# A change to a kernel

A Trainium2 kernel in raw Bass. Each change is traced through the code before it is run; then its result is given, and at the end why.

## The inputs

From the reference program:

~~~python
D_MODEL = 2048
BATCH = 1
SEQ = 256
DEPTH = 1
MEM_LEN = 256
HEAD_DIM = 64
RWKV_WIDTH = D_MODEL // 2
RWKV_HEADS = RWKV_WIDTH // HEAD_DIM
DECAY_LORA = max(32, int(round(1.8 * RWKV_WIDTH ** 0.5 / 32)) * 32)
AAA_LORA = max(32, int(round(1.8 * RWKV_WIDTH ** 0.5 / 32)) * 32)
GATE_LORA = max(32, int(round(0.6 * RWKV_WIDTH ** 0.8 / 32)) * 32)
GN_EPS = 64e-5
SWA_WIDTH = D_MODEL - RWKV_WIDTH
SWA_Q_HEADS = SWA_WIDTH // HEAD_DIM
SWA_KV_HEADS = max(1, SWA_Q_HEADS // 8)
SWA_GROUP = SWA_Q_HEADS // SWA_KV_HEADS
WINDOW = 128
BLOCK = 128
ROPE_THETA = 10000.0
SHIFT_COLS = 3 * RWKV_WIDTH + DECAY_LORA + AAA_LORA + GATE_LORA
SWA_COLS = SWA_WIDTH + 2 * SWA_KV_HEADS * HEAD_DIM
IN_COLS = SHIFT_COLS + SWA_COLS
XATTN_HEADS = 4
XATTN_HEAD_DIM = D_MODEL // XATTN_HEADS
D_FF = ((8 * D_MODEL // 3 + 255) // 256) * 256
RMS_EPS = 1e-6
NEG_INF = -1e30
kernel_name = 'hymba_rwkv7_swa_sink_macaron_layer'
~~~

The reference program's inputs, by name, type and shape:

~~~text
x: float32 [1, 256, 2048]
mem: float32 [1, 256, 2048]
f1_norm: float32 [1, 2048]
f1_gate: float32 [1, 2048, 5632]
f1_up: float32 [1, 2048, 5632]
f1_down: float32 [1, 5632, 2048]
mix_norm: float32 [1, 2048]
w_in: float32 [1, 2048, 4640]
b_in_attn: float32 [1, 1280]
rw_mu: float32 [1, 3360]
rw_w0: float32 [1, 1024]
rw_decay_up: float32 [1, 64, 1024]
rw_a0: float32 [1, 1024]
rw_aaa_up: float32 [1, 64, 1024]
rw_gate_up: float32 [1, 160, 1024]
rw_k_k: float32 [1, 1024]
rw_k_a: float32 [1, 1024]
rw_r_k: float32 [1, 16, 64]
rw_lnx_w: float32 [1, 1024]
rw_lnx_b: float32 [1, 1024]
attn_sinks: float32 [1, 16]
w_out: float32 [1, 2048, 2048]
b_out: float32 [1, 2048]
xa_norm: float32 [1, 2048]
mem_norm: float32 [1, 2048]
w_xq: float32 [1, 2048, 2048]
w_xkv: float32 [1, 2048, 4096]
w_xo: float32 [1, 2048, 2048]
f2_norm: float32 [1, 2048]
f2_gate: float32 [1, 2048, 5632]
f2_up: float32 [1, 2048, 5632]
f2_down: float32 [1, 5632, 2048]
final_norm: float32 [2048]
~~~

## The kernel

This version passes the check below. Parts that the changes do not touch are left out, as marked.

~~~python
from contextlib import ExitStack
import numpy as np
import concourse.bass as bass
from concourse import mybir
F32 = mybir.dt.float32
F32R = mybir.dt.float32r
ALU = mybir.AluOpType
ACT = mybir.ActivationFunctionType
AX_X = mybir.AxisListType.X
P = 128
D = 2048
T = 256
KT = D // P
# ... lines 14 to 18 left out
C = 1024
UN = C // P
# ... lines 21 to 25 left out
L = 64
# ... lines 27 to 29 left out
COLS = 2 * P
# ... lines 31 to 34 left out
STEPS = D_FF // COLS
# ... lines 36 to 105 left out
    def before(self, b, i=0, nb=0):
# ... lines 107 to 121 left out
def build(nc, A, out):
    W, B = Weights(), Blocks()
    full = [True] * 4
    V_UP1, B_UP1 = W.add(full, 2 * STEPS), B.add([0, 1], STEPS)
# ... lines 126 to 136 left out
    V_DOWN2, B_DOWN2 = W.add([True] * 11 + [False], 8), B.add([1, 0], 4)
    X1, MIX, MEM, XA, F2, FINAL = range(6)
    FILL_X, FILL_MIX, FILL_MEM, FILL_XA, FILL_F2 = range(5)
    ctx = ExitStack()
    with ctx:
# ... lines 142 to 144 left out
        def S(name):
            if name not in sems:
                sems[name] = ctx.enter_context(nc.semaphore(name))
            return sems[name]
        def need(eng, i, *names):
            for n in names:
                eng.wait_ge(S(n), i + 1)
# ... lines 152 to 160 left out
        sq = sb("sq", [P, 2, T])
        sqacc = sb("sqacc", [P, T])
        ones = sb("ones", [P, P])
        ident = sb("unit", [P, P])
        ms = sb("ms", [P, T])
        rstd = sb("rstd", [P, T])
        small = sb("small", [P, 152])
# ... lines 168 to 171 left out
        M = sb("M", [P, M_WORDS])
# ... lines 173 to 231 left out
        Yi = xview(1024, UN, P)
        gup = M[:, X0[0]:X0[0] + 2 * C].rearrange("p (a b) -> p a b", b=C)
# ... lines 234 to 238 left out
        Sc = view(512, UN, L)
# ... lines 240 to 244 left out
        KX = view(KT * T, KT, T)
        VX = view(2 * D, 2, D)
# ... lines 247 to 253 left out
        mid = ctx.enter_context(nc.psum_tensor("mid", [P, 4, 512], F32))
        bank = [mid[:, n, :] for n in range(4)]
        b8 = [bk.rearrange("p (u t) -> p u t", t=L) for bk in bank]
        b4 = [bk.rearrange("p (u t) -> p u t", t=P) for bk in bank]
        b2 = [bk.rearrange("p (u t) -> p u t", t=T) for bk in bank]
        two = [mid[:, 2 * n:2 * n + 2, :].rearrange("p b (u t) -> p (b u) t", t=P) for n in range(2)]
        dram_x = nc.dram_tensor("spill_x", (D, T), F32, kind="Internal").ap().rearrange("(t p) n -> p t n", p=P)
        dram_k = nc.dram_tensor("spill_k", (D, T), F32, kind="Internal").ap().rearrange("(t p) n -> p t n", p=P)
        dram_v = nc.dram_tensor("spill_v", (T, D), F32, kind="Internal").ap().rearrange("(t p) n -> p t n", p=P)
# ... lines 263 to 275 left out
        def pc(name, k=0):
            a = PCOL[name] + k
            return par[:, bass.ds(a, 1)] if not isinstance(a, int) else par[:, a:a + 1]
        def plain(eng):
            eng.sem_inc(S("passed"), 1)
        def per_unit(name):
            return par[:, PCOL[name]:PCOL[name] + UN].unsqueeze(2).to_broadcast([P, UN, L])
# ... lines 283 to 290 left out
        def load(sp, v, src, i=0, per=0):
            s, n = v % RING, W.uses(v, i, per)
            if W.count(v) > 1:
                sp.wait_ge(low_ready[s], n - 1)
                if not isinstance(i, int):
                    plain(sp)
            sp.dma_start(raw[:, s, :].rearrange("p (t n) -> p t n", n=src.shape[2]), src).then_inc(raw_landed[s], 16)
        def split_high(act, v, i=0, per=0):
            if W.missing(v):
                return
            s, n = v % RING, W.uses(v, i, per)
            act.wait_ge(raw_landed[s], 16 * n)
            if W.count(v) > 1:
                act.wait_ge(parts_used[s], n - 1)
            act.activation(parts[:, s, :, 0, :], raw[:, s, :].rearrange("p (t n) -> p t n", n=COLS), ACT.Copy)\
               .then_inc(high_ready[s], 1)
        def split_low(dve, v, i=0, per=0):
# ... lines 308 to 311 left out
            dve.tensor_tensor(parts[:, s, :, 1, :], raw[:, s, :].rearrange("p (t n) -> p t n", n=COLS),
                              parts[:, s, :, 0, :].bitcast(F32), ALU.subtract).then_inc(low_ready[s], 1)
        def ahead(split, eng, v, chunks, i=0, per=0):
            for j in range(chunks):
                split(eng, v + j + LEAD, i, per)
# ... lines 317 to 345 left out
        def copy_low(act, b, v_last, i=0, per=0):
            p = B.pair[b]
            act.wait_ge(parts_used[v_last % RING], W.uses(v_last, i, per))
            act.activation(low[:, p, :, :], acc[p][:, :, 1, :], ACT.Copy).then_inc(low_copied, 1)
        def add_low(dve, b, i=0, nb=0):
            p = B.pair[b]
            dve.wait_ge(low_copied, b + 1 + i * nb)
            dve.tensor_tensor(total[:, :, :], acc[p][:, :, 0, :], low[:, p, :, :], ALU.add).then_inc(bank_free[p], 1)
            dve.wait_ge(bank_free[p], 2 + B.before(b, i, nb))
        rb = rstd[:, :].unsqueeze(1).to_broadcast([P, 2, T])
        def fill_act(act, norm, gain, blk, src, fill):
            for e in range(2):
# ... lines 358 to 364 stand in the diff
            plain(act)
            act.activation(sq[:, :, :], src[:, bass.ds(2 * blk, 2), :], ACT.Square).then_inc(S("sq_ready"), 1)
        def fill_dve(dve, gain, blk, src, fill):
            dve.wait_ge(S("xs_high"), 8 * fill + blk + 1)
            for e in range(2):
                k = 2 * blk + e
                m = dve.scalar_tensor_tensor(xs[:, bass.ds(k, 1), 1, :], src[:, bass.ds(k, 1), :], pc(gain, k),
                                             xs[:, bass.ds(k, 1), 0, :].bitcast(F32), ALU.mult, ALU.subtract)
            m.then_inc(S("xs_ready"), 1)
        def filled(fill):
# ... lines 375 to 392 stand in the diff
                for e in range(2):
                    pe.matmul(to[:, 256 + e:257 + e], sqacc[:, e * P:(e + 1) * P], ones[:, 0:1],
                              start=True, stop=True)
            pe.matmul(to[:, 0:T], ones[:, :], sqacc[:, :], start=True, stop=True).then_inc(S("ms_ready"), 1)
        def norm_act(act, norm):
            act.wait_ge(S("ms_eps"), norm + 1)
            if norm == MEM:
                act.activation(small[:, 146:148], small[:, 144:146], ACT.Sqrt)
            act.activation(ms[:, :], ms[:, :], ACT.Sqrt).then_inc(S("root_ready"), 1)
        def norm_dve(dve, norm):
            dve.wait_ge(S("ms_ready"), norm + 1)
            to = bank[2 if norm == MEM else 0]
            if norm == MEM:
                dve.tensor_scalar(small[:, 144:146], to[:, 256:258], RMS_EPS, None, ALU.add)
            dve.tensor_scalar(ms[:, :], to[:, 0:T], RMS_EPS, None, ALU.add).then_inc(S("ms_eps"), 1)
            dve.wait_ge(S("root_ready"), norm + 1)
            if norm == MEM:
                dve.reciprocal(rcol[:, :], small[:, 146:148])
            dve.reciprocal(rstd[:, :], ms[:, :]).then_inc(S("dve_step"), 1)
# ... lines 412 to 415 left out
        def ffn_act(act, ffn, b0, v0, vend):
# ... lines 417 to 421 left out
            def up_part(b, v, step, i=0):
# ... lines 423 to 425 left out
                plain(act)
                act.activation(hs[:, bass.ds(step * 2, 2), 0, :], total[:, :, :], ACT.Copy)\
                   .then_inc(S("hidden_high"), 1)
            gate_part(b0, v0)
            with act.Fori(0, STEPS - 1) as i:
                ahead(split_high, act, v0 + 4, 4, i, 8)
                up_part(b0 + 1, v0 + 4, i, i)
                ahead(split_high, act, v0 + 8, 4, i, 8)
                gate_part(b0 + 2, v0 + 8, i)
            ahead(split_high, act, vend - 4, 4)
            up_part(b0 + 2 * STEPS - 1, vend - 4, STEPS - 1)
        def ffn_dve(dve, ffn, b0, v0, vend):
# ... lines 438 to 440 left out
            def up_part(b, step, i=0):
# ... lines 442 to 451 left out
                dve.tensor_tensor(hs[:, bass.ds(step * 2, 2), 1, :], total[:, :, :],
                                  hs[:, bass.ds(step * 2, 2), 0, :].bitcast(F32), ALU.subtract)\
                   .then_inc(S("hidden_split"), 1)
            gate_part(b0)
            with dve.Fori(0, STEPS - 1) as i:
                own.rounds(i, 2)
                ahead(split_low, dve, v0 + 4, 4, i, 8)
                up_part(b0 + 1, i, i)
                ahead(split_low, dve, v0 + 8, 4, i, 8)
                gate_part(b0 + 2, i)
            own.end(STEPS - 1)
            ahead(split_low, dve, vend - 4, 4)
            up_part(b0 + 2 * STEPS - 1, STEPS - 1)
        def ffn_pe(pe, ffn, b0, v0, vend, norm, fill):
            products(pe, b0, v0, 4, xs, filled(fill))
            norm_pe(pe, norm)
            with pe.Fori(0, STEPS - 1) as i:
# ... lines 469 to 475 left out
        def resid_act(act, res, b, v_last, blk, norm, gain, fill, i=0, per=0):
            copy_low(act, b, v_last, i, per)
            act.wait_ge(S("x_updated"), 8 * res + blk + 1)
            plain(act)
            if fill is None:
# ... lines 481 to 486 stand in the diff
            add_low(dve, b, i, nb)
            xx = x[:, bass.ds(2 * blk, 2), :]
            if bias:
                for e in range(2):
                    xe = x[:, bass.ds(2 * blk + e, 1), :]
                    m = dve.scalar_tensor_tensor(xe, total[:, e:e + 1, :], pc(bias, 2 * blk + e), xe, ALU.add, ALU.add)
# ... lines 493 to 495 left out
            dve.wait_ge(S("x_updated"), 8 * res + blk + 1)
            if fill is not None:
                fill_dve(dve, gain, blk, x, fill)
        @block.sync
        def _(sp):
            def cols(name):
                return A[name].rearrange("(t p) n -> p t n", p=P)
            def piece(w, j, c0):
                return w[:, KC * j:KC * (j + 1), c0:c0 + COLS] if isinstance(c0, int) else \
                    w[:, KC * j:KC * (j + 1), bass.ds(c0, COLS)]
            def ffn(v_up, v_down, pre):
                wg, wu, wd = cols(pre + "_gate"), cols(pre + "_up"), cols(pre + "_down")
                for j in range(8):
                    load(sp, v_up + j, piece((wg, wu)[j // 4], j % 4, 0))
                with sp.Fori(0, STEPS - 1) as i:
                    for j in range(8):
                        load(sp, v_up + 8 + j, piece((wg, wu)[j // 4], j % 4, i * COLS + COLS), i, 8)
                with sp.Fori(0, 8) as i:
                    for j in range(11):
                        load(sp, v_down + j, piece(wd, j, i * COLS), i, 12)
            def square(v, name, c0=0, order=(0, 1, 2, 3)):
                w = cols(name)
                with sp.Fori(0, 8) as i:
                    for j in range(4):
                        load(sp, v + j, piece(w, order[j], i * COLS + c0), i, 4)
            ffn(V_UP1, V_DOWN1, "f1")
            win = cols("w_in")
            for b in range(4):
                for j in range(4):
# ... lines 525 to 531 stand in the diff
                load(sp, V_LORA + j, piece(win, j, LORA_COL))
            for j in range(2):
                load(sp, V_TAIL + j, win[:, 8 * j:8 * j + 8, TAIL_COL:TAIL_COL + P])
            with sp.Fori(0, 12) as i:
                for j in range(4):
                    load(sp, V_RKV + j, piece(win, j, i * COLS), i, 4)
            wkv = cols("w_xkv")
            for j in range(4):
                load(sp, V_MEM + j, piece(wkv, j, 0))
            with sp.Fori(0, TC - 1) as c:
                for m in range(1, 5):
                    for j in range(4):
                        load(sp, V_MEM + 4 * m + j, piece(wkv, j, mem_block(m, c)[1] * COLS), c, 16)
            for m in range(1, 4):
                for j in range(4):
                    load(sp, V_MEM + 4 * m + j, piece(wkv, j, mem_block(m, TC - 1)[1] * COLS), TC - 1, 16)
            square(V_OUT, "w_out", 0, (2, 3, 0, 1))
# ... lines 549 to 556 stand in the diff
        def _(pool):
            pool.memset(small[:, 140:141], 0.0).then_inc(bank_free[0], 1)
            pool.memset(small[:, 141:142], 0.0).then_inc(bank_free[1], 1)
            pool.memset(small[:, 142:143], 0.0).then_inc(S("sq_added"), 1)
            pool.memset(ones[:, :], 1.0 / D).then_inc(S("ones_ready"), 1)
            sum_squares(pool, X1)
            sum_squares(pool, MIX)
# ... lines 564 to 572 stand in the diff
            pool.dma_start(daw[0:64, :], A["rw_decay_up"]).then_inc(S("rw_tables"), 16)
            pool.dma_start(daw[64:128, :], A["rw_aaa_up"]).then_inc(S("rw_tables"), 16)
            pool.wait_ge(S("swa_done"), 4)
            pool.dma_start(dram_q, q_all).then_inc(S("y_spilled"), 16)
            for m in (Bh, Kh, Abd, AakT, Pm):
                pool.memset(m, 0.0).then_inc(S("rw_cleared"), 1)
            for p in range(2):
# ... lines 580 to 590 stand in the diff
                    .then_inc(S("X_pairs"), 1)
                need(pool, c, "X_pairs")
                pool.tensor_tensor(Xi, Xi, ident[:, :].unsqueeze(1).to_broadcast([P, UN, P]), ALU.add)
                for n in range(5):
                    if n:
                        pool.wait_ge(S("P_done"), c * 5 + n)
                    a = rwc["level"][0] + n * P
                    pool.tensor_tensor(Am, Araw, rwt[:, a:a + P].unsqueeze(1).to_broadcast([P, UN, P]), ALU.mult)\
                        .then_inc(S("Am"), 1)
            with pool.Fori(0, TC - 1) as c:
                masks(c)
# ... lines 602 to 608 stand in the diff
            pool.dma_start(x[:, 0:8, :], dram_x[:, 0:8, :]).then_inc(S("x_back"), 16)
            need(pool, 3, "gate_done")
            pool.dma_start(x[:, 8:16, :], dram_x[:, 8:16, :]).then_inc(S("x_back"), 16)
# ... lines 612 to 622 stand in the diff
            if kind == "pe":
                chunk_products(eng, b, v - j % 4, j % 4, 4, xs, None, i, 8, 2)
            elif kind == "act":
                split_high(eng, v + LEAD, i, 8)
                if j % 4 == 3:
                    copy_low(eng, b, v, i, 8)
            else:
                split_low(eng, v + LEAD, i, 8)
                if j % 4 == 3:
                    add_low(eng, b, i, 2)
                    shift_in(eng)
                    for e in range(2):
                        k = i * 4 + 2 * n + e
                        m = eng.scalar_tensor_tensor(rkv[:, bass.ds(k, 1), :], up[:, e:e + 1, :], pc("mu", k),
# ... lines 637 to 644 left out
        def mem_chunk(eng, kind, c, m, j, tiles=range(KC)):
# ... lines 646 to 650 left out
            elif kind == "act":
                split_high(eng, v + j + LEAD, c, 16)
                if j == 3:
                    copy_low(eng, b, v + 3, c, 16)
            else:
                split_low(eng, v + j + LEAD, c, 16)
                if j == 3:
                    add_low(eng, b, c, 4)
                    eng.wait_ge(kv_spilled[odd_one], c * 32 + 16 * (m // 2 + 1))
                    by = rcol[:, :].unsqueeze(2).to_broadcast([P, 2, T]) if by_token else rb
                    eng.tensor_tensor((gate, up)[odd_one][:, :, :], total[:, :, :], by, ALU.mult)\
                       .then_inc(S("kv_out"), 1)
        def mem_store(act, c, m):
            by_token, col = mem_block(m, c)
            act.wait_ge(S("kv_out"), c * 4 + m + 1)
            if by_token:
                dst = dram_v[:, :, bass.ds((col - 8) * COLS, COLS)]
            else:
                dst = dram_k[:, bass.ds(col * 2, 2), :]
            act.dma_start(dst, (gate, up)[m % 2][:, :, :]).then_inc(kv_spilled[m % 2], 16)
        XSCALE = float(D // 4) ** -0.5
        xmax, xneg, xsum, xrec = (small[:, 112 + 4 * n:116 + 4 * n] for n in range(4))
        mx, negm, es, sums, rden = (small[:, 72 + 8 * n:80 + 8 * n] for n in range(5))
        def halves(eng, dst, src, name, mask=None, scale=None):
            for h in range(2):
                rows, co = slice(h * HD, h * HD + HD), slice(h * L, h * L + L)
                if mask is not None:
                    m = eng.tensor_tensor(dst[rows, :, co], src[rows, :, :],
                                          mask[rows, :].unsqueeze(1).to_broadcast([HD, UN, L]), ALU.mult)
                elif scale is not None:
                    m = eng.tensor_tensor(dst[rows, :, co], src[rows, :, :], scale[rows, :, :], ALU.mult)
                elif eng is nc.scalar:
                    m = eng.activation(dst[rows, :, co], src[rows, :, :], ACT.Copy)
                else:
                    m = eng.tensor_copy(dst[rows, :, co], src[rows, :, :])
            if name:
                m.then_inc(S(name), 1)
        def bcast(table):
            return table.unsqueeze(1).to_broadcast([P, UN, L])
        def odd(m, b, e):
            return m.rearrange("p (n two b) -> p n two b", two=2, b=b)[:, :, e, :]
# ... lines 692 to 708 stand in the diff
                for u in range(2):
                    ahead(split_high, act, V_DOWN1 + 12 * u, 12, i, 24)
                    resid_act(act, 0, B_DOWN1 + u, V_DOWN1 + 12 * u + 10, 2 * i + u, MIX, "mix_norm", FILL_MIX, i, 24)
            ahead(split_high, act, V_Q, 4)
            norm_act(act, MIX)
            copy_low(act, B_Q, V_Q + 3)
            for b in range(1, 4):
                ahead(split_high, act, V_Q + 4 * b, 4)
                copy_low(act, B_Q + b, V_Q + 4 * b + 3)
            ahead(split_high, act, V_KV, 4)
            copy_low(act, B_KV, V_KV + 3)
            ahead(split_high, act, V_LORA, 4)
            copy_low(act, B_LORA, V_LORA + 3)
            need(act, 0, "v_turned", "vpad_cleared")
            for g in range(2):
                vp = vpad[:, g, :].rearrange("p (b e n) -> p b e n", b=2, e=2)
                for e in range(2):
                    m = act.activation(vp[:, :, e, e * HD:(e + 1) * HD],
                                       bank[1].rearrange("p (b n) -> p b n", n=P)[:, 0:2, g * HD:(g + 1) * HD],
                                       ACT.Copy)
            m.then_inc(S("vpad_ready"), 1)
            need(act, 0, "k_selected")
            act.activation(kpad, mid[:, 2:4, :].rearrange("p b (u t) -> p (b u) t", t=T), ACT.Copy)\
               .then_inc(S("kpad_ready"), 1)
            ahead(split_high, act, V_TAIL, 4)
            copy_low(act, B_TAIL, V_TAIL + 1)
# ... lines 735 to 741 stand in the diff
                square(act, MEM, i * 2, x)
                rkv_chunk(act, "act", i, 2)
                need(act, i, "sinks_less_max")
                act.activation(es, es, ACT.Exp).then_inc(S("sink_exp"), 1)
                for h in range(4):
                    act.activation(sc[:, h, 0:128], sc[:, h, 0:128], ACT.Exp, bias=negm[:, h:h + 1],
# ... lines 748 to 753 left out
                square(act, MEM, i * 2 + 1, x)
                need(act, i, "probs_turned")
                act.activation(pt, mid[:, 0:3, :].rearrange("p b (u t) -> p (b u) t", t=P), ACT.Copy)\
# ... lines 757 to 759 left out
            def prepare(n, step):
                if step == 0:
                    ts = bass.ds(n * L, L)
                    if not isinstance(n, int):
                        plain(act)
                    act.activation(tzc, lora[:, 0, ts], ACT.Copy).then_inc(S("tz_copied"), 1)
                    need(act, n, "kk_raw")
                    act.activation(t2, kk, ACT.Square).then_inc(S("kk_sq"), 1)
                if step == 1:
# ... lines 769 to 773 left out
                    act.activation(t2, b8[0], ACT.Sqrt).then_inc(S("kk_norm"), 1)
                if step == 2:
                    need(act, n, "cum_ready")
                    act.activation(Wx[:, :, 1:65], cum, ACT.Exp, scale=-DECAY)
                    act.activation(Winv, cum, ACT.Exp, scale=DECAY).then_inc(S("W_ready"), 1)
            def turn(n, *parts):
                for part in parts:
                    dst, src = ((Araw, two[0]), (Bh, two[1]), (Kh, two[0]), (Vc, b8[2]))[part]
                    need(act, n, ("A_prod", "B_turned", "K_turned", "V_turned")[part])
                    act.activation(dst, src, ACT.Copy).then_inc(S(("A_ready", "BT_ready", "KT_ready", "Vc_ready")[part]), 1)
            def scaled_blocks(n, *parts):
                ts = bass.ds(n * L, L)
# ... lines 786 to 790 left out
            def solve(c, more):
                for n in range(5):
                    act.wait_ge(S("P_done"), c * 5 + n + 1)
                    act.activation(Pm, two[0], ACT.Copy).then_inc(S("P_ready"), 1)
# ... lines 795 to 807 left out
            def mem_split(g):
                last = V_RKV + 44 + g
                act.wait_ge(parts_used[last % RING], W.uses(last))
                for e in range(2):
                    fill_act(act, MEM, "mem_norm", 2 * g + e, x, FILL_MEM)
# ... lines 813 to 832 left out
            norm_act(act, MEM)
# ... lines 834 to 839 left out
            def round_(c, more):
                solve(c, more)
                need(act, c, "R_done")
                act.activation(Rc, b8[0], ACT.Copy).then_inc(S("R_ready"), 1)
                mem(c, 5)
                need(act, c, "U_done")
                act.activation(Uc, b8[1], ACT.Copy).then_inc(S("U_ready"), 1)
                mem(c, 6)
                need(act, c, "y_done")
                act.activation(cum, b8[2], ACT.Copy).then_inc(S("y_copied"), 1)
                mem(c, 7)
                need(act, c, "S_new")
                halves(act, Sbd, Sc, None)
                need(act, c, "y_centred")
                act.activation(t2, t1, ACT.Square).then_inc(S("y_sq"), 1)
                mem(c, 8)
                need(act, c, "y_var")
                act.activation(t2, t2, ACT.Sqrt).then_inc(S("y_root"), 1)
# ... lines 858 to 866 left out
            with act.Fori(0, TC - 1) as c:
# ... lines 868 to 871 left out
            for g in range(2):
                act.activation(hs[:, YT0 + 8 + 4 * g:YT0 + 12 + 4 * g, 0, :], y_swa[:, 4 * g:4 * g + 4, :], ACT.Copy)\
                   .then_inc(S("y_high"), 1)
            for g in range(4):
                act.wait_ge(S("y_gated"), g + 1)
                act.activation(hs[:, YT0 + 2 * g:YT0 + 2 * g + 2, 0, :], rkv[:, 2 * g:2 * g + 2, :], ACT.Copy)\
                   .then_inc(S("y_high"), 1)
            with act.Fori(0, 4) as i:
                for u in range(2):
                    ahead(split_high, act, V_OUT + 4 * u, 4, i, 8)
                    resid_act(act, 1, B_OUT + u, V_OUT + 4 * u + 3, 2 * i + u, XA, "xa_norm", FILL_XA, i, 8)
            ahead(split_high, act, V_XQ, 4)
            norm_act(act, XA)
            copy_low(act, B_XQ, V_XQ + 3)
            with act.Fori(0, 3) as i:
                for u in range(1, 3):
                    ahead(split_high, act, V_XQ + 4 * u, 4, i, 8)
                    copy_low(act, B_XQ + u, V_XQ + 4 * u + 3, i, 8)
            ahead(split_high, act, V_XQ + 28, 4)
            copy_low(act, B_XQ + 7, V_XQ + 31)
            def x_exp(h):
                act.wait_ge(S("x_negmax"), h + 1)
                for q in range(2):
                    k = 2 * (h % 2) + q
                    m = act.activation(SX[:, k, :], b2[h % 2][:, q, :], ACT.Exp, scale=XSCALE,
                                       bias=xneg[:, k:k + 1], accum_out=xsum[:, k:k + 1])
                m.then_inc(S("x_exp"), 1)
            def x_out(h):
                act.wait_ge(S("x_turned"), h + 1)
                act.activation(PX[:, 2 * (h % 2):2 * (h % 2) + 2, :], b2[2], ACT.Copy).then_inc(S("x_probs"), 1)
                for g in range(2):
                    act.wait_ge(S("o_done"), 2 * h + g + 1)
                    a = YT0 + 4 * h + 2 * g
                    act.activation(hs[:, a:a + 2, 0, :], b2[3 - g], ACT.Copy).then_inc(S("o_high"), 1)
# ... lines 906 to 910 left out
            with act.Fori(0, 4) as i:
                for u in range(2):
                    ahead(split_high, act, V_XO + 4 * u, 4, i, 8)
                    resid_act(act, 2, B_XO + u, V_XO + 4 * u + 3, 2 * i + u, F2, "f2_norm", FILL_F2, i, 8)
            ahead(split_high, act, V_UP2, 4)
            norm_act(act, F2)
            ffn_act(act, 1, B_UP2, V_UP2, V_DOWN2)
# ... lines 918 to 927 stand in the diff
            dve.wait_ge(S("par_landed"), 16)
            for b in range(8):
                dve.wait_ge(S(f"x_landed{b // 2}"), 16)
                fill_dve(dve, "f1_norm", b, x, FILL_X)
                if b % 2:
                    split_low(dve, V_UP1 + b // 2)
            ahead(split_low, dve, V_UP1 + 1, 3)
            norm_dve(dve, X1)
            ffn_dve(dve, 0, B_UP1, V_UP1, V_DOWN1)
            with dve.Fori(0, 4) as i:
                for u in range(2):
                    ahead(split_low, dve, V_DOWN1 + 12 * u, 12, i, 24)
                    resid_dve(dve, 0, B_DOWN1 + u, 2 * i + u, "mix_norm", FILL_MIX, 0.5, None, i, 2)
            ahead(split_low, dve, V_Q, 4)
            norm_dve(dve, MIX)
            def scaled(b, dst, bias, k, name):
# ... lines 944 to 947 left out
                dve.tensor_tensor(dst, dst, par[:, a:a + 2].unsqueeze(2).to_broadcast([P, 2, T]), ALU.add)\
                   .then_inc(S(name), 1)
            scaled(B_Q, q_all[:, 0:2, :], "b_q", 0, "q_in")
            for b in range(1, 4):
                ahead(split_low, dve, V_Q + 4 * b, 4)
                scaled(B_Q + b, q_all[:, 2 * b:2 * b + 2, :], "b_q", 2 * b, "q_in")
            ahead(split_low, dve, V_KV, 4)
            scaled(B_KV, k_v, "b_kv", 0, "kv_in")
            ahead(split_low, dve, V_LORA, 4)
            dve.wait_ge(S("swa_tables"), 16)
            need(dve, 0, "k_swapped", "kv_in")
            dve.tensor_tensor(ktmp, bank[0][:, 0:T], sc_("sin"), ALU.mult)
# ... lines 960 to 962 left out
            def lora_part(b, dst, ntiles, mu):
# ... lines 964 to 966 left out
                for e in range(ntiles):
                    m = dve.scalar_tensor_tensor(dst[:, e, :], up[:, e, :], pc(mu, e), shifted[:, e, 1:257],
                                                 ALU.mult, ALU.add)
                m.then_inc(S("lora_ready"), 1)
            lora_part(B_LORA, lora[:, 0:2, :], 2, "mu_lora")
            ahead(split_low, dve, V_TAIL, 4)
            lora_part(B_TAIL, lora[:, 2:3, :], 1, "mu_tail")
            need(dve, 0, "vpad_ready")
            with dve.Fori(0, 4) as i:
                own.rounds(i, 11)
                qi = q_all[:, bass.ds(i * 2, 2), :]
# ... lines 978 to 980 left out
                cosb = sc_("cos").unsqueeze(1).to_broadcast([P, 2, T])
                sinb = sc_("sin").unsqueeze(1).to_broadcast([P, 2, T])
# ... lines 983 to 987 left out
                dve.tensor_scalar(vg, vpad[:, bass.ds(i // 2, 1), :].rearrange("p a (b n) -> p (a b) n", n=P), 1.0, None,
# ... lines 989 to 991 left out
                for h in range(4):
                    dve.wait_ge(S("swa_scores"), i * 4 + h + 1)
                    m = dve.scalar_tensor_tensor(sc[:, h, :], bank[h][:, 0:384], HD ** -0.5, sc_("band"),
# ... lines 995 to 1000 left out
                sink = par[:, bass.ds(i * 4 + PCOL["sinks"], 4)].unsqueeze(1).to_broadcast([P, 2, 4])
# ... lines 1002 to 1014 left out
                dve.tensor_tensor(sc[:, :, 0:128], sc[:, :, 0:128], rden[:, 0:4].unsqueeze(2).to_broadcast([P, 4, 128]),
                                  ALU.mult)
                dve.tensor_tensor(sc[:, :, 128:384], sc[:, :, 128:384],
                                  rden[:, 4:8].unsqueeze(2).to_broadcast([P, 4, 256]), ALU.mult)\
# ... lines 1019 to 1085 left out
            def solve(c, more):
                for n, b in enumerate(LEVELS):
                    dve.wait_ge(S("Y_more"), c * 5 + n + 1)
                    yo = Yi.rearrange("p u (n two b) -> p (u n) two b", two=2, b=b)[:, :, 1, :]
                    dve.tensor_tensor(yo, yo, bank[2].rearrange("p (n b) -> p n b", b=b), ALU.add)\
                       .then_inc(S("Y_level"), 1)
                    if n < 4:
                        dve.wait_ge(S("X_more"), c * 4 + n + 1)
                        xo = Xi.rearrange("p u (n two b) -> p (u n) two b", two=2, b=b)[:, :, 0, :]
                        dve.tensor_tensor(xo, xo, bank[3].rearrange("p (n b) -> p n b", b=b), ALU.add)\
# ... lines 1096 to 1099 left out
            def round_(c, more):
                ts = bass.ds(c * L, L)
# ... lines 1102 to 1111 left out
                dve.tensor_tensor(Sc, Sc, b8[3], ALU.add).then_inc(S("S_sum"), 1)
                need(dve, c, "S_sum")
                dve.tensor_tensor(Sc, Sc, WL.unsqueeze(2).to_broadcast([P, UN, L]), ALU.mult).then_inc(S("S_new"), 1)
# ... lines 1115 to 1131 left out
                else:
                    mem(c, 9, 10, 11)
                    for g in range(2):
                        need(dve, g, "y_high")
                        t = slice(YT0 + 8 + 4 * g, YT0 + 12 + 4 * g)
# ... lines 1137 to 1177 left out
            scale_b(0)
            values(8, 9, 10, 11)
            take_k(0)
            values(12)
            mem_split(0)
            values(13)
# ... lines 1184 to 1197 stand in the diff
                round_(c, True)
            own.end(TC - 1)
            round_(TC - 1, False)
            for g in range(4):
                need(dve, g, "gate_done")
                dve.tensor_tensor(rkv[:, 2 * g:2 * g + 2, :], rkv[:, 2 * g:2 * g + 2, :], b2[g], ALU.mult)\
                   .then_inc(S("y_gated"), 1)
            for g in range(4):
                need(dve, 2 + g, "y_high")
                t = slice(YT0 + 2 * g, YT0 + 2 * g + 2)
# ... lines 1208 to 1210 left out
            with dve.Fori(0, 4) as i:
                for u in range(2):
                    ahead(split_low, dve, V_OUT + 4 * u, 4, i, 8)
                    resid_dve(dve, 1, B_OUT + u, 2 * i + u, "xa_norm", FILL_XA, 1.0, "b_out", i, 2)
            ahead(split_low, dve, V_XQ, 4)
            norm_dve(dve, XA)
            def x_query(b, blk, i=0):
                add_low(dve, b, i, 2)
                dve.tensor_tensor(QX[:, bass.ds(2 * blk, 2), :], total[:, :, :], rb, ALU.mult).then_inc(S("xq_ready"), 1)
            x_query(B_XQ, 0)
            with dve.Fori(0, 3) as i:
                for u in range(1, 3):
                    ahead(split_low, dve, V_XQ + 4 * u, 4, i, 8)
                    x_query(B_XQ + u, 2 * i + u, i)
            ahead(split_low, dve, V_XQ + 28, 4)
# ... lines 1226 to 1233 left out
            def x_norm(h):
# ... lines 1235 to 1238 left out
                dve.tensor_tensor(SX[:, k:k + 2, :], SX[:, k:k + 2, :],
                                  xrec[:, k:k + 2].unsqueeze(2).to_broadcast([P, 2, T]), ALU.mult)\
# ... lines 1241 to 1254 left out
            with dve.Fori(0, 4) as i:
                for u in range(2):
                    ahead(split_low, dve, V_XO + 4 * u, 4, i, 8)
                    resid_dve(dve, 2, B_XO + u, 2 * i + u, "f2_norm", FILL_F2, 1.0, None, i, 2)
            ahead(split_low, dve, V_UP2, 4)
            norm_dve(dve, F2)
            ffn_dve(dve, 1, B_UP2, V_UP2, V_DOWN2)
            with dve.Fori(0, 3) as i:
                for u in range(2):
                    ahead(split_low, dve, V_DOWN2 + 12 * u, 12, i, 24)
                    resid_dve(dve, 3, B_DOWN2 + u, 2 * i + u, None, None, 0.5, None, i, 2)
            for u in range(6, 8):
# ... lines 1267 to 1276 stand in the diff
            pe.wait_ge(S("ident_landed"), 16)
            ffn_pe(pe, 0, B_UP1, V_UP1, V_DOWN1, X1, FILL_X)
            with pe.Fori(0, 4) as i:
                for u in range(2):
                    products(pe, B_DOWN1 + u, V_DOWN1 + 12 * u, 11, hs, hidden(0), i, 24, 2)
            products(pe, B_Q, V_Q, 4, xs, filled(FILL_MIX))
# ... lines 1283 to 1288 left out
            need(pe, 0, "kv_in")
            pe.matmul(bank[0][:, 0:T], sc_("swap"), k_v[:, 0, :], start=True, stop=True).then_inc(S("k_swapped"), 1)
            for e in range(2):
                m = pe.transpose(bank[1][:, e * P:(e + 1) * P], k_v[:, 1, e * P:(e + 1) * P], ident[:, :])
# ... lines 1293 to 1298 left out
            for t in range(KT):
# ... lines 1300 to 1306 left out
                m = pe.matmul(acc[0][:, 0, 1, :], parts[:, s, a, 1, c0:c0 + P], xs[:, t, 0, :],
                              start=False, stop=t == KT - 1, skip_group_check=True)
# ... lines 1309 to 1313 left out
            with pe.Fori(0, 4) as i:
# ... lines 1315 to 1317 left out
                pe.matmul(bank[0], sc_("swap"), q_all[:, bass.ds(i * 2, 2), :], start=True, stop=True)\
# ... lines 1319 to 1321 left out
                for h in range(4):
                    kp = kpad[:, bass.ds(i // 2 * 2 + h % 2, 1), :]
                    pe.matmul(bank[h][:, 0:128], qg[:, h // 2, 0:128], kp[:, :, 0:128], start=True, stop=True)
                    pe.matmul(bank[h][:, 128:384], qg[:, h // 2, 128:256], kp[:, :, :], start=True, stop=True)\
# ... lines 1326 to 1328 left out
                for piece in range(3):
                    for h in range(4):
                        m = pe.transpose(bank[piece][:, h * P:(h + 1) * P], sc[:, h, piece * P:(piece + 1) * P],
# ... lines 1332 to 1335 left out
                for e in range(2):
                    for q in range(2):
                        terms = [(0, o, 0) for o in range(2)] if q == 0 else \
                            [(blk, o, 1 + blk) for o in range(2) for blk in range(2)]
                        for n, (blk, o, piece) in enumerate(terms):
                            m = pe.matmul(b2[3][:, e, q * P:(q + 1) * P], vg[:, 2 * blk + o, :],
# ... lines 1342 to 1353 left out
            def prepare(n, step):
                if step == 0:
                    need(pe, n, "tz_copied")
                    for h in range(2):
                        rows = slice(64 * h, 64 * h + 64)
# ... lines 1359 to 1362 left out
                if step == 1:
                    need(pe, n, "kk_sq")
                    pe.matmul(bank[0], rc("same_head"), t2, start=True, stop=True).then_inc(S("kk_sum"), 1)
# ... lines 1366 to 1387 left out
            def solve(c, more):
                need(pe, c, "KT_ready", "Vc_ready", "Y_init")
                for n, b in enumerate(LEVELS):
# ... lines 1391 to 1398 left out
                    units(lambda u: two[0][:, u, :], lambda u: Am[:, u, :], lambda u: Yi[:, u, :], "P_done")
# ... lines 1400 to 1408 left out
            def round_(c, more):
                solve(c, more)
                for u in range(UN):
                    pe.matmul(b8[0][:, u, :], Abd[:, u, :], Sc[:, u, :], start=True, stop=False, skip_group_check=True)
# ... lines 1413 to 1418 left out
                units(lambda u: b8[1][:, u, :], lambda u: Yi[:, u, :], lambda u: Rc[:, u, :], "U_done")
# ... lines 1420 to 1436 left out
                pe.matmul(bank[0], rc("same_head"), cum, start=True, stop=True).then_inc(S("y_sum"), 1)
                need(pe, c, "rkr", "S_sum")
                pe.matmul(bank[3], rc("same_head"), Rc, start=True, stop=True).then_inc(S("bonus_sum"), 1)
                mem(c, 8)
                need(pe, c, "y_sq")
                pe.matmul(bank[1], rc("same_head"), t2, start=True, stop=True).then_inc(S("y_sqsum"), 1)
# ... lines 1443 to 1476 left out
            norm_pe(pe, MEM)
            values(15)
            mem_chunk(pe, "pe", 0, 0, 0)
            mem_chunk(pe, "pe", 0, 0, 1)
            prod_a(0)
            mem_chunk(pe, "pe", 0, 0, 2)
            pe.wait_ge(S("ms_eps"), MEM + 1)
            turn_b(0)
# ... lines 1485 to 1496 stand in the diff
                    u = 2 * g + e
                    pe.matmul(b2[g][:, e, :], gup[:, 0, u * P:(u + 1) * P], lora[:, 1, :], start=True, stop=False,
                              skip_group_check=True)
                    m = pe.matmul(b2[g][:, e, :], gup[:, 1, u * P:(u + 1) * P], lora[:, 2, :], start=False, stop=True,
                                  skip_group_check=True)
# ... lines 1502 to 1504 left out
            with pe.Fori(0, 4) as i:
                for u in range(2):
                    products(pe, B_OUT + u, V_OUT + 4 * u, 4, hs, mixed, i, 8, 2, first_tile=YT0, order=(2, 3, 0, 1))
            products(pe, B_XQ, V_XQ, 4, xs, filled(FILL_XA))
            norm_pe(pe, XA)
            with pe.Fori(0, 3) as i:
# ... lines 1511 to 1517 stand in the diff
                    pe.wait_ge(S("x_exp"), h - 1)
                for q in range(2):
                    for t in range(4):
                        m = pe.matmul(b2[h % 2][:, q, :], QX[:, 4 * h + t, q * P:(q + 1) * P], KX[:, 4 * h + t, :],
                                      start=t == 0, stop=t == 3)
                m.then_inc(S("x_scores"), 1)
            def x_out(h):
# ... lines 1525 to 1533 left out
                for g in range(2):
                    for e in range(2):
                        a = h * 512 + (2 * g + e) * P
                        for t in range(2):
                            m = pe.matmul(b2[3 - g][:, e, :], VX[:, t, a:a + P], PX[:, 2 * (h % 2) + t, :],
# ... lines 1539 to 1548 left out
            with pe.Fori(0, 4) as i:
                for u in range(2):
                    products(pe, B_XO + u, V_XO + 4 * u, 4, hs, attended, i, 8, 2, first_tile=YT0)
            ffn_pe(pe, 1, B_UP2, V_UP2, V_DOWN2, F2, FILL_F2)
            with pe.Fori(0, 4) as i:
                for u in range(2):
                    products(pe, B_DOWN2 + u, V_DOWN2 + 12 * u, 11, hs, hidden(1), i, 24, 2)
            norm_pe(pe, FINAL)
def kernel(**inputs):
# ... lines 1558 to 1563 left out
    arrays, A = {}, {}
    def dram(name, a):
        arrays[name] = _np.ascontiguousarray(a)
        A[name] = nc.dram_tensor(name, a.shape, _mybir.dt.from_np(a.dtype), kind="ExternalInput").ap()
# ... lines 1568 to 1570 left out
    columns_of = {
# ... lines 1572 to 1576 left out
        "sinks": _np.broadcast_to(f["attn_sinks"][0], (P, 16)), "final_norm": tiles(f["final_norm"]),
    }
    for n in ("f1_norm", "mix_norm", "mem_norm", "xa_norm", "f2_norm"):
# ... lines 1580 to 1585 left out
    dram("mem_t", f["mem"][0].T)
# ... lines 1587 to 1590 left out
    build(nc, A, out)
    r = _run(nc, [arrays], core_ids=[0])
    return _np.ascontiguousarray(r.results[0]["out_t"].T).reshape(1, T, D)
~~~

## The check

Each version is built for the chip and then run in the instruction-level simulator with its race detector on. The run must end, and the outputs must be finite and agree with the reference within bounds. A version can fail by a data race, a semaphore race, a deadlock, NaN or inf, wrong values, a read of memory that it has not written, or a refusal by the build. The simulator fills memory that was never written with NaN and refuses most reads of bytes that still belong to an earlier tile. The race detector takes semaphore waits and drains, with what follows from them, as order. Queue order serves between TensorE's matmuls and transposes, except in the row-tile case below; on another engine it does not order a compute instruction's write after an earlier compute instruction's read, whatever the distance. It also counts as data races, when nothing orders them, two engines on one PSUM bank and 32-partition quadrant, reads included; two matmuls from different row tiles of one tiling mode into one bank and quadrant; and two Pool instructions in which different Q7 cores both read or both write the same 16 partitions, the cores being counted from each operand's start partition. A wait on an engine's compute instruction covers its earlier compute instructions. Most reads of SBUF or PSUM bytes last written under another tensor's name are refused, padding included.

## Change 1, to the kernel above

~~~diff
--- before.py
+++ after.py
@@ -358,7 +358,7 @@
                 k = 2 * blk + e
                 m = act.activation(xs[:, bass.ds(k, 1), 0, :], src[:, bass.ds(k, 1), :], ACT.Copy, scale=pc(gain, k))
             m.then_inc(S("xs_high"), 1)
-            if norm != MEM:
+            if norm not in (X1, MEM):
                 square(act, norm, blk, src)
         def square(act, norm, blk, src):
             act.wait_ge(S("sq_added"), 16 * norm + 2 * blk + 1)
@@ -375,18 +375,32 @@
             def ready(pe, j):
                 pe.wait_ge(S("xs_ready"), 8 * fill + 2 * (j + 1))
             return ready
-        def sum_squares(pool, norm):
-            if norm:
-                pool.wait_ge(S("ms_ready"), norm)
-            pool.memset(sqacc[:, :], 0.0).then_inc(S("sq_cleared"), 1)
-            pool.wait_ge(S("sq_cleared"), norm + 1)
-            with pool.Fori(0, 8) as blk:
+        def sum_squares(pool, norm, blocks=8, beside=None):
+            def block_squares(blk):
                 pool.wait_ge(S("sq_ready"), 8 * norm + blk + 1)
                 pool.tensor_tensor(sqacc[:, :], sqacc[:, :], sq[:, 0, :], ALU.add).then_inc(S("sq_added"), 1)
                 pool.wait_ge(S("sq_added"), 16 * norm + 2 * blk + 2)
                 pool.tensor_tensor(sqacc[:, :], sqacc[:, :], sq[:, 1, :], ALU.add).then_inc(S("sq_added"), 1)
                 pool.wait_ge(S("sq_added"), 16 * norm + 2 * blk + 3)
+            if norm:
+                pool.wait_ge(S("ms_ready"), norm)
+            pool.memset(sqacc[:, :], 0.0).then_inc(S("sq_cleared"), 1)
+            pool.wait_ge(S("sq_cleared"), norm + 1)
+            if beside:
+                for blk in range(blocks):
+                    beside(blk)
+                    block_squares(blk)
+            else:
+                with pool.Fori(0, blocks) as blk:
+                    block_squares(blk)
         def norm_pe(pe, norm):
+            if norm == FINAL:
+                pe.wait_ge(S("sq_added"), 16 * norm + 15)
+                pe.matmul(bank[0][:, 0:T], ones[:, :], sqacc[:, :], start=True, stop=False)
+                pe.wait_ge(S("sq_ready"), 8 * norm + 8)
+                pe.matmul(bank[0][:, 0:T], ones[:, :], sq[:, 0, :], start=False, stop=False)
+                pe.matmul(bank[0][:, 0:T], ones[:, :], sq[:, 1, :], start=False, stop=True).then_inc(S("ms_ready"), 1)
+                return
             pe.wait_ge(S("sq_added"), 16 * norm + 17)
             to = bank[2 if norm == MEM else 0]
             if norm == MEM:
@@ -481,6 +495,9 @@
                 act.wait_ge(S("sq_added"), 2 * (8 * norm + blk) + 1)
                 plain(act)
                 act.activation(sq[:, :, :], x[:, bass.ds(2 * blk, 2), :], ACT.Square).then_inc(S("sq_ready"), 1)
+                for e in range(2):
+                    xe = x[:, bass.ds(2 * blk + e, 1), :]
+                    act.activation(xe, xe, ACT.Copy, scale=pc(gain, 2 * blk + e))
             else:
                 fill_act(act, norm, gain, blk, x, fill)
         def resid_dve(dve, res, b, blk, gain, fill, half, bias=None, i=0, nb=0):
@@ -525,7 +542,7 @@
                     load(sp, V_Q + 4 * b + j, piece(win, j, Q_COL + COLS * b))
                 if b == 0:
                     sp.wait_ge(S("x_updated"), 8)
-                    sp.dma_start(dram_x, x[:, :, :]).then_inc(S("x_spilled"), 16)
+                sp.dma_start(dram_x[:, 4 * b:4 * b + 4, :], x[:, 4 * b:4 * b + 4, :]).then_inc(S("x_spilled"), 16)
             for j in range(4):
                 load(sp, V_KV + j, piece(win, j, KV_COL))
             for j in range(4):
@@ -549,8 +566,11 @@
             square(V_XQ, "w_xq")
             square(V_XO, "w_xo")
             ffn(V_UP2, V_DOWN2, "f2")
-            for g in range(4):
-                sp.wait_ge(S("out_ready"), g + 1)
+            for g in (0, 1, 3, 2):
+                if g == 3:
+                    sp.wait_ge(S("last_out_ready"), 1)
+                else:
+                    sp.wait_ge(S("out_ready"), g + 1)
                 sp.dma_start(out_v[:, 4 * g:4 * g + 4, :], x[:, 4 * g:4 * g + 4, :]).then_inc(S("stored"), 16)
             sp.wait_ge(S("stored"), 64)
         @block.gpsimd
@@ -564,9 +584,13 @@
             pool.dma_start(swt, A["swa_consts"]).then_inc(S("swa_tables"), 16)
             pool.memset(vpad[:, :, :], 0.0).then_inc(S("vpad_cleared"), 1)
             pool.memset(shifted[:, :, 0:1], 0.0).then_inc(S("shift_cleared"), 1)
-            pool.wait_ge(S("x_spilled"), 16)
             pool.wait_ge(S("xs_ready"), 8 * FILL_MEM)
-            pool.dma_start(x[:, :, :], A["mem_t"].rearrange("(t p) n -> p t n", p=P)).then_inc(S("mem_landed"), 16)
+            mem_in = A["mem_t"].rearrange("(t p) n -> p t n", p=P)
+            pool.wait_ge(S("x_spilled"), 64)
+            for g in range(4):
+                if g:
+                    need(pool, (0, 0, 0, 1)[g], ("", "kv_in", "lora_ready", "lora_ready")[g])
+                pool.dma_start(x[:, 4 * g:4 * g + 4, :], mem_in[:, 4 * g:4 * g + 4, :]).then_inc(S("mem_landed"), 16)
             sum_squares(pool, MEM)
             pool.wait_ge(S("swa_probs"), 4)
             pool.dma_start(rwt, A["rw_consts"]).then_inc(S("rw_tables"), 16)
@@ -580,11 +604,11 @@
                 pool.memset(small[:, 148 + p:149 + p], 0.0).then_inc(kv_spilled[p], 16)
             pool.wait_ge(S("rw_tables"), 48)
             pool.wait_ge(S("xs_ready"), 8 * FILL_MEM + 4)
-            pool.memset(Yi, 0.0).then_inc(S("Y_cleared"), 1)
+            pool.memset(Yi, 0.0).then_inc(S("pool_cleared"), 1)
             pool.wait_ge(S("rkv_ready"), 12)
             pool.memset(Vbd, 0.0)
             pool.memset(Sbd, 0.0)
-            pool.memset(Sc, 0.0).then_inc(S("state_cleared"), 1)
+            pool.memset(Sc, 0.0).then_inc(S("pool_cleared"), 1)
             def masks(c):
                 need(pool, c, "A_ready")
                 pool.tensor_tensor(Xi, Araw, rc("pair").unsqueeze(1).to_broadcast([P, UN, P]), ALU.mult)\
@@ -602,7 +626,7 @@
             masks(TC - 1)
             pool.dma_start(y_swa, dram_q).then_inc(S("y_back"), 16)
             pool.wait_ge(S("P_done"), 5 * TC)
-            pool.memset(gup[0:96, 1, :], 0.0).then_inc(S("gup_cleared"), 1)
+            pool.memset(gup[0:96, 1, :], 0.0).then_inc(S("pool_cleared"), 1)
             pool.dma_start(gup[:, 0, :], A["rw_gate_up"][0:128, :]).then_inc(S("gup_landed"), 16)
             pool.dma_start(gup[96:128, 1, :], A["rw_gate_up"][128:160, :]).then_inc(S("gup_landed"), 16)
             need(pool, TC - 1, "U_done")
@@ -612,11 +636,17 @@
             need(pool, 5, "y_split")
             for p in range(2):
                 pool.wait_ge(kv_spilled[p], 16 * 9)
-            pool.dma_start(KX, dram_k).then_inc(S("kv_back"), 16)
-            pool.dma_start(VX, dram_v).then_inc(S("kv_back"), 16)
-            sum_squares(pool, XA)
+            def kv_piece(g):
+                k, v = slice(2 * g, 2 * g + 2), slice(COLS * g, COLS * (g + 1))
+                pool.dma_start(KX[:, k, :], dram_k[:, k, :]).then_inc(S("kv_back"), 16)
+                pool.dma_start(VX[:, :, v], dram_v[:, :, v]).then_inc(S("kv_back"), 16)
+            sum_squares(pool, XA, 8, kv_piece)
             sum_squares(pool, F2)
-            sum_squares(pool, FINAL)
+            sum_squares(pool, FINAL, 7)
+            pool.wait_ge(S("root_ready"), FINAL + 1)
+            pool.wait_ge(S("rstd_ready"), 1)
+            pool.tensor_tensor(x[:, 12:16, :], x[:, 12:16, :], rstd[:, :].unsqueeze(1).to_broadcast([P, 4, T]),
+                               ALU.mult).then_inc(S("last_out_ready"), 1)
         def rkv_chunk(eng, kind, i, j, n0=0):
             n = n0 + j // 4
             v, b = V_RKV + 4 * n0 + j, B_RKV + n
@@ -692,17 +722,26 @@
         @block.scalar
         def _(act):
             act.dma_start(par[:, :], A["params"]).then_inc(S("par_landed"), 16)
+            need(act, 0, "ones_ready")
+            act.activation(small[:, 150:151], ones[:, 0:1], ACT.Square)
             xin = A["x_t"].rearrange("(t p) n -> p t n", p=P)
             for g in range(4):
                 act.dma_start(x[:, 4 * g:4 * g + 4, :], xin[:, 4 * g:4 * g + 4, :]).then_inc(S(f"x_landed{g}"), 16)
             act.dma_start(ident[:, :], A["ident"]).then_inc(S("ident_landed"), 16)
             act.wait_ge(S("par_landed"), 16)
-            for b in range(8):
-                act.wait_ge(S(f"x_landed{b // 2}"), 16)
-                fill_act(act, X1, "f1_norm", b, x, FILL_X)
-                if b % 2:
-                    split_high(act, V_UP1 + b // 2)
-            ahead(split_high, act, V_UP1 + 1, 3)
+            for g in range(4):
+                act.wait_ge(S(f"x_landed{g}"), 16)
+                fill_act(act, X1, "f1_norm", 2 * g, x, FILL_X)
+                fill_act(act, X1, "f1_norm", 2 * g + 1, x, FILL_X)
+                split_high(act, V_UP1 + g)
+                if g:
+                    square(act, X1, 2 * g - 2, x)
+                    square(act, X1, 2 * g - 1, x)
+            split_high(act, V_UP1 + 4)
+            square(act, X1, 6, x)
+            square(act, X1, 7, x)
+            split_high(act, V_UP1 + 5)
+            split_high(act, V_UP1 + 6)
             norm_act(act, X1)
             ffn_act(act, 0, B_UP1, V_UP1, V_DOWN1)
             with act.Fori(0, 4) as i:
@@ -735,7 +774,7 @@
             need(act, 1, "lora_ready")
             act.activation(lora[0:64, 0, :], lora[0:64, 0, :], ACT.Tanh)
             act.activation(lora[:, 1:3, :], lora[:, 1:3, :], ACT.Sigmoid).then_inc(S("lora_act"), 1)
-            act.wait_ge(S("mem_landed"), 16)
+            act.wait_ge(S("mem_landed"), 64)
             with act.Fori(0, 4) as i:
                 for j in range(2):
                     rkv_chunk(act, "act", i, j)
@@ -918,10 +957,12 @@
             with act.Fori(0, 3) as i:
                 for u in range(2):
                     ahead(split_high, act, V_DOWN2 + 12 * u, 12, i, 24)
-                    resid_act(act, 3, B_DOWN2 + u, V_DOWN2 + 12 * u + 10, 2 * i + u, FINAL, None, None, i, 24)
+                    resid_act(act, 3, B_DOWN2 + u, V_DOWN2 + 12 * u + 10, 2 * i + u, FINAL, "final_norm", None, i, 24)
             for u in range(6, 8):
                 ahead(split_high, act, V_DOWN2 + 12 * u, 12)
-                resid_act(act, 3, B_DOWN2 + u, V_DOWN2 + 12 * u + 10, u, FINAL, None, None)
+                if u == 7:
+                    act.activation(small[:, 150:151], ones[:, 0:1], ACT.Sqrt)
+                resid_act(act, 3, B_DOWN2 + u, V_DOWN2 + 12 * u + 10, u, FINAL, "final_norm", None)
             norm_act(act, FINAL)
         @block.vector
         def _(dve):
@@ -1184,14 +1225,14 @@
             mem_split(1)
             values(14)
             mem_split(2)
-            need(dve, 0, "Y_cleared")
+            need(dve, 0, "pool_cleared")
             take_b(0)
             values(15)
             mem_split(3)
             norm_dve(dve, MEM)
             for j in range(4):
                 mem_chunk(dve, "dve", 0, 0, j)
-            need(dve, 0, "state_cleared")
+            need(dve, 1, "pool_cleared")
             take_v(0)
             with dve.Fori(0, TC - 1) as c:
                 own.rounds(c, 11)
@@ -1267,10 +1308,10 @@
                 ahead(split_low, dve, V_DOWN2 + 12 * u, 12)
                 resid_dve(dve, 3, B_DOWN2 + u, u, None, None, 0.5)
             norm_dve(dve, FINAL)
-            for k in range(KT):
-                m = dve.scalar_tensor_tensor(x[:, k, :], x[:, k, :], pc("final_norm", k), rstd[:, :], ALU.mult, ALU.mult)
-                if k % 4 == 3:
-                    m.then_inc(S("out_ready"), 1)
+            dve.sem_inc(S("rstd_ready"), 1)
+            for g in range(3):
+                dve.tensor_tensor(x[:, 4 * g:4 * g + 4, :], x[:, 4 * g:4 * g + 4, :],
+                                  rstd[:, :].unsqueeze(1).to_broadcast([P, 4, T]), ALU.mult).then_inc(S("out_ready"), 1)
         @block.tensor
         def _(pe):
             need(pe, 0, "ones_ready")
@@ -1485,12 +1526,12 @@
             turn_k(0)
             mem_chunk(pe, "pe", 0, 0, 3)
             turn_v(0)
-            need(pe, 0, "state_cleared")
+            need(pe, 1, "pool_cleared")
             with pe.Fori(0, TC - 1) as c:
                 round_(c, True)
             round_(TC - 1, False)
             pe.wait_ge(S("gup_landed"), 32)
-            need(pe, 0, "gup_cleared")
+            need(pe, 2, "pool_cleared")
             need(pe, TC - 1, "bonus", "y_var")
             for g in range(4):
                 for e in range(2):
@@ -1511,7 +1552,7 @@
                 for u in range(1, 3):
                     products(pe, B_XQ + u, V_XQ + 4 * u, 4, xs, None, i, 8, 2)
             products(pe, B_XQ + 7, V_XQ + 28, 4, xs)
-            pe.wait_ge(S("kv_back"), 32)
+            pe.wait_ge(S("kv_back"), 256)
             def x_scores(h):
                 pe.wait_ge(S("xq_ready"), 2 * h + 2)
                 if h >= 2:
~~~

### Trace

1. Hunks in order.
- `fill_act`: no `square` for X1.
- `sum_squares`: gains `blocks`, `beside`; touches `sqacc`, `sq`, `sq_ready`, `sq_added`.
- `norm_pe`: FINAL sums `sqacc`, `sq[:,0]`, `sq[:,1]` into `bank[0]`.
- `resid_act` (fill None): ScalarE scales `x` in place after the Square.
- Sync: spill of `x` in four DMAs, `x_spilled` up to 64.
- Sync: stores in order 0, 1, 3, 2; new `last_out_ready`.
- Pool: `mem_t` load in four DMAs, `mem_landed` up to 64.
- Pool: three clear semaphores merge into `pool_cleared`.
- Pool: `kv_back` in 16 DMAs; FINAL with 7 blocks; Pool scales `x[:, 12:16]` after `root_ready`, `rstd_ready`.
- ScalarE: dummy Square and Sqrt into `small[:, 150:151]`; X1 squares delayed; `mem_landed` 64; gain `final_norm`.
- VectorE: `pool_cleared` waits; `sem_inc(rstd_ready)`; three multiplies.
- TensorE: `pool_cleared` waits; `kv_back` 256.

2. X1 squares. `square` waits `sq_added >= 2*blk + 1`. The initial memset gives 1, so block 0 passes. Block 3 needs 7, block 7 needs 15, each reached after Pool's two adds of the block before. The order of squares is 0,1 (g=1), 2,3, 4,5, then 6,7: eight in order. `split_high` covers V_UP1+0..3 in the loop, then +4, +5, +6; the old `ahead(V_UP1 + 1, 3)` gave the same three if LEAD is 3, which is not printed. Can a cycle form? Pool needs only `sq_ready`, so none does.

3. Dummy Square at the start. It reads `ones` after `ones_ready` and writes `small[:, 150:151]`, inside 152 columns. The `kv_spilled` memsets use 148 and 149. The later dummy Sqrt writes the same column, long after waits on later ScalarE increments have come back round. Closed.

4. Spill. For b=0 the wait `x_updated >= 8` precedes the first DMA, and the sequencer issues the other three later. Four increments give 64; Pool waits for 64, the full count, before overwriting `x`. Does Pool's wait block the loads of V_Q? Sync issues them without needing Pool past `sum_squares(MIX)`. No cycle.

5. Memory load. g=0 goes at once, g=1 needs `kv_in >= 1`, g=2 `lora_ready >= 1`, g=3 `lora_ready >= 2`. VectorE produces these before `need(dve, 0, "vpad_ready")`, with no dependence on `mem_landed`; `vpad_cleared` is raised earlier on Pool. ScalarE waits 64, the total. The waits are only stricter than before.

6. `pool_cleared`. Increments come from Yi (1), Sc (2), gup (3), all on Pool. VectorE waits 1 and 2, TensorE 2 and 3. One engine increments in program order, with waits between them, so each count names one memset. A risk of ambiguity is small.

7. `kv_back`. 8 pieces times 2 DMAs times 16 is 256, matching TensorE's wait. Slices: KX rows 0:2 to 14:16 of 16; VX columns 0:256 to 1792:2048. The waits on `y_split` and `kv_spilled` stay ahead. The `ms_ready >= XA` wait, now ahead of these loads too, was met long before.

8. FINAL counts, norm 5. `sq_added` starts at 81. Seven blocks add 14, giving 95 = 16*5+15, matching `norm_pe`. ScalarE block 7 waits `2*(40+7)+1 = 95`, met. TensorE waits `sq_ready >= 48`, the Square of block 7, then reads `sq`. The group has `start=True` only on its first matmul. The counts agree.

9. In-place scaling on ScalarE, block 0 of FINAL:
`act.activation(sq[:, :, :], x[:, bass.ds(2 * blk, 2), :], ACT.Square).then_inc(S("sq_ready"), 1)`
then, with no wait,
`act.activation(xe, xe, ACT.Copy, scale=pc(gain, 2 * blk + e))`.
The Square reads `x[:, 0:2]`; the next two instructions write `x[:, 0]` and `x[:, 1]`. Is the write ordered after the read? No wait on `sq_ready` by ScalarE and no drain stands between them. The check states that off TensorE queue order does not order a compute instruction's write after an earlier compute instruction's read, whatever the distance. The lines are consecutive in the diff, so nothing unseen lies between. This is a write-after-read race on `x`, met at i=0, u=0 on every schedule, and again for blocks 1 to 7.

10. Who reads the scaled `x`? VectorE's multiplies follow `root_ready >= 6`, raised by ScalarE's last Sqrt, which covers the earlier Copies. Pool waits on `root_ready` too. That side is ordered.

11. `rstd_ready`. `norm_dve` issues `dve.reciprocal(rstd...).then_inc(S("dve_step"), 1)`; lines 412 to 415 are left out, so a wait on `dve_step` before `dve.sem_inc` cannot be seen. The Trainium skill, page "PSUM — Partial Sum Buffer", says a sequencer-side increment is no completion signal. Without such a wait Pool's read of `rstd` would race; this remains possible only, and comes after step 9.

12. Tail. Pool scales tiles 12:16, VectorE 0:12, disjoint, all in SBUF. `out_ready` reaches 3; Sync waits 1, 2, then `last_out_ready`, then 3 for g=2. `stored` reaches 64. Pool's multiply is ordered after its earlier reads by its waits. Values: x·gain·rstd, with the Square meant to see unscaled `x`.

13. Weighing. All counts close, no deadlock appears, and the operands are legal. The one fault certain from the printed lines is step 9, the unordered ScalarE write of `x` after the Square's read; the `rstd` read of step 11 is later and uncertain. The forecast is a data race reported on `x` in the first FINAL block.

Verdict before the run: it fails with a data race (chance of passing: 10 in 100).

### Result

The version failed with a data race.

~~~text
RaceCondition: Single-core race (core 0)
WRITE(M) without proper synchronization with prior op READ(M) which is Activation instruction #1263, but this WRITE is only synchronized with Activation instructions through #1262.
Prior Instruction I-2762 : ACT Activation out=[dt.float32@sq_set:[[512, 128], [1, 512]]] in=[dt.float32@M_set:R[Activation_tmp_2760][[27632, 128], [1, 512]], 0, 1, 0] func=ActivationFunctionType.Square  update:S[sq_ready]++1
Current Instruction I-2769 : ACT Activation out=[dt.float32@M_set:R[Activation_tmp_2760][[27632, 128], [1, 256]]] in=[dt.float32@M_set:R[Activation_tmp_2760][[27632, 128], [1, 256]], 0, dt.float32@par_set:R[Activation_tmp_2767][[221, 128], [1, 1]], 0] func=ActivationFunctionType.Copy 
~~~

## Trying a fix

Step 9 found this fault. Prior I-2762 is the Square reading 512 elements of M_set, `x[:, 0:2]`; current I-2769 is the first Copy, writing 256 there. The wait must cover Activation #1263; only #1262 is covered. ScalarE needs its own `sq_ready` wait before the Copies.

~~~diff
--- before.py
+++ after.py
@@ -496,4 +496,6 @@
                 plain(act)
                 act.activation(sq[:, :, :], x[:, bass.ds(2 * blk, 2), :], ACT.Square).then_inc(S("sq_ready"), 1)
+                act.wait_ge(S("sq_ready"), 8 * norm + blk + 1)
+                plain(act)
                 for e in range(2):
                     xe = x[:, bass.ds(2 * blk + e, 1), :]
~~~

Five earlier norms leave `sq_ready` at 40, so block 0 waits for 41 and block 7 for 48, each raised by the Square just issued; no cycle forms. `plain(act)` follows the printed pattern after a register-valued wait. Left over is Pool's read of `rstd` after `rstd_ready`, which rests on the left-out end of `norm_dve`. VectorE read `rstd` right after it in the passing kernel, so a wait there is likely. A pass is expected. Chance of passing: 86 in 100.

The patched version passed the check.

The run confirms that `sq_ready` at `8 * norm + blk + 1` orders each Square before both Copies; it was not run on a chip. The patch cures the fault: the Copies now start only after the Square has completed. The cause gives the Square's operand as "`x[:, 0:2]`", but the message holds a register address and names no block. The wait on `rstd` at the end of `norm_dve` was a guess at left-out lines.

## Why change 1 failed

The deciding rule is the check's own: off TensorE, queue order does not order a compute instruction's write after an earlier compute instruction's read. The Square also stands in the passing kernel. There ScalarE wrote nothing to `x` after it, and VectorE applied `final_norm` only after `root_ready`, raised by a later ScalarE Sqrt that covers the Square.

Harm on a chip is not settled and not run: the Trainium skill, page "VectorE: DVE Perf Modes", measures stale same-engine reads after writes, which is a different order of accesses from this write after a read.

The trace in hindsight. Step 9 decided it, with the right pair and the right rule. Its "i=0, u=0" is likely, but the message names no block.

One phrase is false. Step 2 says "Pool needs only `sq_ready`"; for X1 Pool also waits on `sq_cleared >= 1` and on `sq_added` from 2 to 17. These are its own increments, so the no-cycle finding stands. The counts 64, 256, 81, 95 and 48 recompute correctly.

Step 11 rested on left-out lines. The patched version keeps `dve.sem_inc(S("rstd_ready"), 1)` unchanged and draws no race, so that second doubt is settled for the simulator only. Step 2 rested its match with the old `ahead` on a LEAD of 3, which is not printed, and the no-cycle claims of steps 4 and 5 leaned on unprinted lines; the pass shows that no deadlock arose.

To carry over. When a compute instruction's write of a buffer is placed on an engine other than TensorE after a compute instruction of the same engine that reads the same bytes, at whatever distance, check that a drain, or a wait that covers the reader directly or through what follows from it, stands between the two; the race detector does not count queue order there.
